# A change to a kernel

A Trainium2 kernel in raw Bass. Each change is traced through the code before it is run; then its result is given, and at the end why.

## The inputs

From the reference program:

~~~python
D_MODEL = 2048
BATCH = 1
SEQ = 256
DEPTH = 1
N_Q_HEADS = 16
N_KV_HEADS = 4
Q_GROUP = N_Q_HEADS // N_KV_HEADS
HEAD_DIM = 128
WINDOW = 128
BLOCK = 128
ATTN_WIDTH = N_Q_HEADS * HEAD_DIM
KV_WIDTH = N_KV_HEADS * HEAD_DIM
SSM_WIDTH = D_MODEL // 2
SSM_GROUP = 16
SSM_GROUPS = SSM_WIDTH // SSM_GROUP
SSM_STATE = 64
DT_MIN = 1e-3
DT_MAX = 1e-1
PEER_HEADS = 8
N_KEYS = 128
N_EXPERTS = N_KEYS * N_KEYS
PEER_QDIM = 256
PEER_HALF = PEER_QDIM // 2
PEER_TOPK = 16
PEER_TOKEN_BLOCK = 128
RMS_EPS = 1e-6
IN_WIDTH = ATTN_WIDTH + 2 * KV_WIDTH + SSM_WIDTH + 2 * D_MODEL
IN_SPLITS = (ATTN_WIDTH, ATTN_WIDTH + KV_WIDTH, ATTN_WIDTH + 2 * KV_WIDTH,
             ATTN_WIDTH + 2 * KV_WIDTH + SSM_WIDTH,
             ATTN_WIDTH + 2 * KV_WIDTH + SSM_WIDTH + D_MODEL)
MIX_WIDTH = D_MODEL
ATTN_WIDTH_2 = MIX_WIDTH // 2
REC_WIDTH = MIX_WIDTH - ATTN_WIDTH_2
N_ATTN_HEADS = 8
V_HEAD_DIM = ATTN_WIDTH_2 // N_ATTN_HEADS
QK_NOPE_DIM = 128
QK_ROPE_DIM = 64
Q_BLOCK = 128
def setup_inputs(seed=0):
    out = dict(first_inputs(seed))
    for name, value in second_inputs(seed + 1).items():
        if name != "x":
            out[name + "_2"] = value
    return out
def setup_inputs(seed=0):
    import zlib
    import numpy as np
    out = dict(_drawn_inputs(seed))
    spreads = {}
    factors = {'mix_norm_g': 3.569,
     'q_norm_g': 6.414,
     'k_norm_g': 6.442,
     'attn_sink': 3.943,
     'ssm_a_re': 64.0,
     'q_norm_g_2': 2.703,
     'k_head_norm_g_2': 2.68,
     'b_rgate_2': 6.192,
     'b_igate_2': 2.901,
     'ffn_norm_g_2': 7.547,
     'ssm_b_re': 2.902,
     'ssm_b_im': 2.893,
     'ssm_c_re': 2.805,
     'ssm_c_im': 2.923,
     'ffn_norm_g': 4.398,
     'conv_b_2': 3.257,
     'attn_out_norm_g_2': 2.903,
     'rec_out_norm_g_2': 2.909}
    for name, (base, spread) in spreads.items():
        noise = np.random.default_rng([zlib.crc32(name.encode()), seed]).standard_normal(out[name].shape)
        drawn = base * np.exp(spread * noise) if base else spread * noise
        out[name] = __import__('jax').numpy.asarray(drawn.astype(out[name].dtype))
    for name, factor in factors.items():
        out[name] = (out[name] * factor).astype(out[name].dtype)
    return out
~~~

## The kernel

This version passes the check below. Parts that the changes do not touch are left out, as marked.

~~~python
from contextlib import ExitStack
import numpy as np
import concourse.bass as bass
from concourse import mybir
F32 = mybir.dt.float32
I32 = mybir.dt.int32
U32 = mybir.dt.uint32
ALU = mybir.AluOpType
ACT = mybir.ActivationFunctionType
AX = mybir.AxisListType.X
ds = bass.ds
P = 128
T = 256
NT = T // P
D = 2048
KD = D // P
SLOTS = 8
SLOT = 2048
KS = 4
EPS = 1e-6
# ... lines 21 to 28 left out
NKEY, TOPK, PH = 128, 16, 8
# ... lines 30 to 34 left out
DENSE = 32
SKIP = 32768
Q_LORA, KV_LORA, ROPE, NH2 = 512, 256, 64, 8
NOPE = 128
QKD = NOPE + ROPE
W_C = Q_LORA + KV_LORA + ROPE
# ... lines 41 to 46 left out
R_U, R_QKV, R_GATE, R_GLU, R_AO, R_WO, R_PQ = 0, 1, 4, 8, 10, 12, 14
R_IN2, R_MID, R_WO2, R_PQ2 = 16, 19, 20, 22
B_U, B_QKV, B_GLU, B_AO, B_WO, B_PQ = 0, 1, 8, 12, 14, 16
B_IN2, B_UQ, B_WO2, B_PQ2 = 20, 23, 27, 31
# ... lines 51 to 54 left out
def uses(b, r):
    return r + MORE_USES[b] if isinstance(r, int) and r >= R_IN2 else r
# ... lines 57 to 61 left out
        self.eng, self.sem, self.n = eng, sem, 0
# ... lines 63 to 66 left out
    def wait(self, upto=None):
# ... lines 68 to 70 left out
    def link(self, ins):
        self.add(ins)
        self.wait()
# ... lines 74 to 83 left out
def turned_at(n):
    u, g = divmod(n, GRP)
    return 2 * u + g // 8 if u and g % 8 == 7 and 2 * u + g // 8 < UNITS else None
GATE_T = 8
# ... lines 88 to 97 stand in the diff
        def sb(name, cols, dt=F32):
            return ctx.enter_context(nc.sbuf_tensor(name, [P, cols], dt))
        def sem(name):
            return ctx.enter_context(nc.semaphore(name))
        wring = sb("wring", SLOTS * SLOT)
        big = sb("big", SLOTS * SLOT)
        xs = sb("xs", NT * D)
# ... lines 105 to 111 stand in the diff
        h = hs[:, :].rearrange("p (t c) -> p t c", t=NT)
        hT = ht[:, :].rearrange("p (k n) -> p k n", k=KD)
# ... lines 114 to 117 left out
        ident = cn[:, 0:128]
# ... lines 119 to 126 left out
        stat = cn[:, 602:634]
        iota16 = cn[:, 128:144]
        ones_c = cn[:, 636:637]
        par = cn[:, 640:752]
        tok_mod = cn[:, 752:760]
# ... lines 132 to 149 stand in the diff
        tb_evac = sem("tb_evac")
        dve = sem("dve_steps")
# ... lines 152 to 191 left out
        x_ready = sem("x_ready")
# ... lines 193 to 213 left out
        acc_used = sem("row_sums_used")
# ... lines 215 to 219 left out
        du_evac = sem("dense_up_evacuated")
# ... lines 221 to 230 left out
        par_loaded = sem("par_loaded")
# ... lines 232 to 238 stand in the diff
        c_rms = sem("latent_rms")
# ... lines 240 to 244 left out
        lru_act = sem("lru_activated")
# ... lines 246 to 255 stand in the diff
        s2_done = sem("scores2_done")
# ... lines 257 to 268 left out
        gain = sc[:, 0:D]
# ... lines 270 to 298 left out
        NB = 3
# ... lines 300 to 374 left out
        msq2, rms2, rs2 = sm2[:, 0:34], sm2[:, 34:66], sm2[:, 66:98]
# ... lines 376 to 389 left out
        def _(sp):
            def fill(b, src, r):
                if not (isinstance(r, int) and r == 0):
                    sp.wait_ge(wused[b], uses(b, r))
                n = src.shape[1] * src.shape[2]
                dst = wslot[:, b, 0:n].rearrange("p (k n) -> p k n", k=src.shape[1])
                sp.dma_start(dst, src).then_inc(wfull[b], 16)
            def fill_round(w, r, col):
                for b in range(SLOTS):
# ... lines 399 to 405 stand in the diff
            with sp.Fori(0, 4) as i:
                fill_round(w_in, i + R_GATE, i * 1024 + 4096)
            with sp.Fori(0, 2) as i:
                for b in range(SLOTS):
# ... lines 410 to 472 left out
        def _(pool):
# ... lines 474 to 527 left out
            def fetch(layer, m, table, index):
                slot_free(layer, m)
                pool.indirect_dma_start(
                    out=gslot[:, m % RING, :], out_offset=None, in_=table[0],
# ... lines 532 to 538 stand in the diff
                                  allow_small_or_imprecise_dtypes=True))
                st.link(pool.affine_select(out=below, in_=below, compare_op=ALU.is_gt, fill=0.0, base=0,
                                           pattern=[[-1, P]], channel_multiplier=1))
                pool.sem_inc(pop_const, 1)
# ... lines 543 to 558 left out
            pool.wait_ge(x_ready, 16)
            for i in range(ROPE // 2):
# ... lines 561 to 573 stand in the diff
        def _(pe):
            def dense_slot(b, r, lhs, used, kt=KD, w_cols=512):
                g, per = b // 4, kt // KS
                if b % per == 0 and used is not None:
                    pe.wait_ge(pair_evac[g if per == 4 else (b // 2) % 2], used)
                pair = g if per == 4 else (b // 2) % 2
                pe.wait_ge(wfull[b], uses(b, r) * 16 + 16)
                for kk in range(KS):
                    k = (b % per) * KS + kk
                    for t in range(NT):
                        mm = pe.matmul(dense_bank[2 * pair + t][:, 0:w_cols], lhs[:, k, t * P:(t + 1) * P],
                                       wslot[:, b, kk * w_cols:(kk + 1) * w_cols], start=(k == 0),
                                       stop=(k == kt - 1))
                mm.then_inc(wused[b], 1)
            def dense_slot_T(b, r, rhs, used):
# ... lines 589 to 592 left out
                for kk in range(KS):
                    k = (b % 4) * KS + kk
                    for c in range(4):
                        mm = pe.matmul(dense_bank[2 * g + c // 2][:, (c % 2) * T:(c % 2 + 1) * T],
# ... lines 597 to 599 left out
            batches = [0]
            def transpose_tiles(src, ready, level):
                for t in range(NT):
                    pe.wait_ge(ready, level + t + 1)
                    for kk in range(4):
                        n = batches[0]
                        if n >= 2:
                            pe.wait_ge(tb_evac, n - 1)
                        for j in range(4):
                            c = (kk * 4 + j) * P
# ... lines 610 to 624 stand in the diff
            tr.then_inc(sp_t, 1)
            def b_times_u(k, m):
                pe.wait_ge(bu_used, k * 8 + 2 * m + 2)
                for part in range(2):
                    for s in (2 * m, 2 * m + 1):
                        q, d = q_and_d(s)
                        rows = slice(32 * q, 32 * q + 32)
                        mm = pe.matmul(mb[s % 2][:, part * T:(part + 1) * T], b_t[rows, d, part, :],
# ... lines 633 to 739 left out
            with pe.Fori(0, 2) as i:
                for b in range(SLOTS):
# ... lines 742 to 753 stand in the diff
                tr.then_inc(keys_t, 1)
            def key_scores(layer, b_pq, i):
                pe.wait_ge(pair_evac[i % 4 // 2], 2 * b_pq + 2 * (i // 4) + i % 2 + 1)
# ... lines 757 to 759 left out
                for t in range(NT):
                    mm = pe.matmul(mb[i % 2][:, t * P:(t + 1) * P], pqT[:, i % 3, t * P:(t + 1) * P],
                                   keyT[i // PH][:, i % PH, :], start=True, stop=True)
                mm.then_inc(sk_done, 1)
            def sum_squares(layer, part):
                pe.wait_ge(pop_dve, 5 * layer + part + 1)
                for t in range(NT):
                    for hd in range(4 * part, 4 * part + 4):
                        mm = pe.matmul(tb[0][:, 0:P], ones_m, squares[:, t, hd, :], start=(part == t == hd == 0),
# ... lines 769 to 771 left out
            def turn_sums(layer):
                pe.wait_ge(pop_dve, 5 * layer + 3)
                pe.transpose(tb[1][:, 0:P], pop, ident).then_inc(pop_pe, 1)
            def list_product(layer):
                pe.wait_ge(pop_dve, 5 * layer + 4)
                pe.matmul(tb[1][:, P:P + DENSE], ones_m, sub(rHT), start=True, stop=True).then_inc(pop_pe, 1)
            def turn_early(n):
                pe.wait_ge(spread_ready, n + 1)
                pe.matmul(tb[0][:, 256:256 + GRP], sub(rCA)[:, 0:P], tok_div, start=True, stop=True).then_inc(turned, 1)
            def query_chunk(layer, r_pq, b_pq, i):
                b, r = query_slot(i, r_pq)
# ... lines 783 to 799 stand in the diff
                        sum_squares(layer, 0)
                    elif (i, part) == (8, 2):
                        sum_squares(layer, 1)
                    elif (i, part) == (9, 1):
                        turn_sums(layer)
                    elif (i, part) == (9, 3):
                        list_product(layer)
# ... lines 807 to 814 stand in the diff
                pe.wait_ge(sk_evac, CHUNKS * (layer + 1))
            def down_quarter(layer, i):
                r, part = divmod(i, 4)
                bank = dense_out[r // 2 % 2]
                if part == 0:
                    pe.wait_ge(sdn_full[r % 2], 16 * (layer * (DENSE // 2) + r // 2 + 1))
                    if r % 2 == 0 and r >= 4:
                        pe.wait_ge(dd_evac, layer * (DENSE // 2) + r // 2 - 1)
                for k in range(4 * part, 4 * part + 4):
                    mm = pe.matmul(bank[:, (r % 2) * T:(r % 2 + 1) * T], sdn[:, r % 2, k * P:(k + 1) * P], hT[:, k, :],
# ... lines 825 to 889 left out
            def expert_products(layer):
# ... lines 891 to 894 left out
                for u in range(UNITS + 1):
                    for g in range(GRP):
# ... lines 897 to 909 left out
                        for i in range(quarter_at(n), quarter_at(n + 1)):
# ... lines 911 to 916 stand in the diff
                pe.wait_ge(gates_loaded, 32)
                pe.wait_ge(xc_ready, 1)
                for hh in range(NH2):
                    if hh >= 2:
                        pe.wait_ge(gate_act, 2 * (hh - 1))
                    for g in range(2):
# ... lines 923 to 934 stand in the diff
                if b == 4:
                    lru_gates()
                dense_slot_T(b, R_IN2 + 2, hT, 2 * (B_IN2 + 2))
            pe.wait_ge(c_ready, 1)
            for t in range(NT):
                for n_tr, lo in ((4, 0), (2, 4)):
                    n = batches[0]
                    pe.wait_ge(tb_evac, n - 1)
# ... lines 943 to 974 left out
            with pe.Fori(0, NH2 // 2) as i2:
# ... lines 976 to 998 left out
                for e in range(2):
# ... lines 1000 to 1002 left out
                    for n, (t, key) in enumerate(((0, 0), (1, 0), (1, 1))):
                        mm = pe.matmul(dense_bank[e][:, t * P:(t + 1) * P], head_v[e][:, key, :],
                                       prob2T[e][:, n * P:(n + 1) * P], start=(n == 0), stop=(n != 1),
                                       skip_group_check=True)
                    mm.then_inc(o2_done, 1)
            for b in (6, 7):
# ... lines 1009 to 1026 stand in the diff
                        n = batches[0]
                        act.wait_ge(tb_filled, n + 1)
                        act.activation(hT[:, kk * 4:(kk + 1) * 4, t * P:(t + 1) * P],
# ... lines 1030 to 1042 stand in the diff
            act.dma_start(step2, a["ssm_log_step"].rearrange("l d (g two) -> (l d g) two",
# ... lines 1044 to 1114 left out
            def attention_head(j, g, r, used):
# ... lines 1116 to 1144 left out
                act.wait_ge(glu_used, used)
                for t in range(NT):
                    act.activation(glu_sg[:, t, :], dense_bank[2 + t][:, :], ACT.Sigmoid).then_inc(pair_evac[1], 1)
# ... lines 1148 to 1151 left out
            evac_tiles()
            def peer_soft(u, b):
# ... lines 1154 to 1166 stand in the diff
                                   tb[n % 2][:, :], ACT.Copy).then_inc(keys_evac, 1)
                for i in range(CHUNKS):
                    b, r = query_slot(i, r_pq)
                    act.wait_ge(wused[b], r + 1)
                    if i >= 3:
                        act.wait_ge(sk_done, CHUNKS * layer + i - 2)
                    act.activation(pqT[:, i % 3, :], dense_bank[i % 4][:, 0:T], ACT.Copy).then_inc(
                        pair_evac[i % 4 // 2], 1)
                    act.wait_ge(sk_done, CHUNKS * layer + i + 1)
                    act.activation(score_of[:, :, i % PH, i // PH, :],
                                   mb[i % 2][:, 0:T].rearrange("p (t c) -> p t c", t=NT), ACT.Copy).then_inc(sk_evac, 1)
                    if i in (9, 10):
                        peer_soft(layer * UNITS + i - 9, i - 9)
# ... lines 1180 to 1208 left out
            def peer_units(layer):
                base = layer * UNITS
                for u in range(UNITS):
                    for k in range(TOPK):
# ... lines 1213 to 1218 left out
                            copy_gates(layer, gate_batch_at(n) // 2)
# ... lines 1220 to 1229 stand in the diff
                src = (a[name][0].rearrange("j (k p) -> (j k) p", p=P) if name == "conv_w_2"
                       else a[name][0].rearrange("(k p) -> k p", p=P))
# ... lines 1232 to 1244 stand in the diff
            act.activation(trig, ang, ACT.Sin, scale=TWO_PI_BELOW).then_inc(trig_ready, 1)
# ... lines 1246 to 1248 left out
            act.activation(lp[:, 8:16], lp[:, 0:8], ACT.Exp, scale=-1.0).then_inc(lam_act, 1)
# ... lines 1250 to 1252 left out
            act.wait_ge(c_msq, 1)
# ... lines 1254 to 1292 left out
            def up_evac(b):
                act.wait_ge(wused[b], uses(b, R_MID) + 1)
                dst, col = (q2f, b * 512) if b < 3 else (kv2f, (b - 3) * 512)
                for t in range(NT):
                    act.activation(dst[:, t, col:col + 512], dense_bank[2 * (b % 2) + t][:, :],
                                   ACT.Copy).then_inc(pair_evac[b % 2], 1)
# ... lines 1299 to 1305 left out
            act.wait_ge(pair_evac[1], 2 * B_WO2 - 2)
# ... lines 1307 to 1314 stand in the diff
                for e in range(2):
                    j = i2 * 2 + e
                    act.wait_ge(o2_done, j + 1)
                    hj = ds(j, 1)
# ... lines 1319 to 1329 left out
                for e in range(2):
                    j = i2 * 2 + e
                    act.wait_ge(nm2_ready, j + 3)
                    for t, (lo, hi) in enumerate(tile_keys):
                        act.activation(prob2[e][:, lo:hi], prob2[e][:, lo:hi], ACT.Exp, bias=att[e][0][:, t:t + 1],
                                       accum_out=att[e][1][:, t:t + 1]).then_inc(p2_exp, 1)
                for e in range(2):
                    j = i2 * 2 + e
                    act.wait_ge(pt2_done, j + 1)
# ... lines 1339 to 1345 stand in the diff
            st = Steps(v, dve)
            v.sem_inc(bu_used, 2)
            v.sem_inc(de_ready, 2)
            v.sem_inc(y_evac, 1)
# ... lines 1350 to 1369 stand in the diff
            v.wait_ge(ssm_loaded, 48)
# ... lines 1371 to 1547 left out
            with v.Fori(0, 2) as i:
                for g in range(2):
                    v.wait_ge(wused[4 * g + 3], i + R_AO + 1)
                    for t in range(NT):
                        m = proj[:, t, ds(i * 1024 + (C_GA + g * 512), 512)]
                        v.tensor_tensor(m, dense_bank[2 * g + t][:, :], m, ALU.mult).then_inc(pair_evac[g], 1)
                    v.wait_ge(pair_evac[g], i * 2 + (2 * B_AO + 2))
                    for t in range(NT):
                        m = proj[:, t, ds(i * 1024 + (C_GA + g * 512), 512)]
                        gb = proj[:, t, ds(i * 1024 + (C_GB + g * 512), 512)]
                        st.add(v.tensor_tensor(m, m, gb, ALU.add))
                    st.wait()
# ... lines 1560 to 1576 stand in the diff
                c = 16 * s
# ... lines 1578 to 1717 left out
            def take_gates(layer, b):
                v.wait_ge(gate_done, layer * GRP + b + 1)
                if b == 0:
                    v.wait_ge(dd_evac, (layer + 1) * (DENSE // 2))
                w = dense_w[:, :, b * 16:(b + 1) * 16]
                v.tensor_tensor(w, gate_bank[:, 0:16 * DENSE].rearrange("p (n r) -> p r n", r=DENSE), w,
# ... lines 1724 to 1730 stand in the diff
                rank_keys(layer)
# ... lines 1732 to 1740 left out
                for u in range(UNITS + 1):
                    for k in range(TOPK):
# ... lines 1743 to 1769 left out
                            add_row_sums(layer, 0, 3)
# ... lines 1771 to 1788 stand in the diff
                st.add(v.tensor_scalar(a0[:, t, :], inv_freq, pos_f[:, t:t + 1], None, ALU.mult))
# ... lines 1790 to 1869 left out
            def branch_mean(n):
                v.wait_ge(sums_done, 2 * n + 1)
                v.tensor_scalar(stat[:, 24 + 2 * n:26 + 2 * n], mb[0][:, 0:2], 1.0 / REC, EPS, ALU.mult,
                                ALU.add).then_inc(sums_done, 1)
# ... lines 1874 to 1886 stand in the diff
            branch_mean(0)
            q2f = big[:, 5760:8832]
            rope_k = c2[:, :, Q_LORA + KV_LORA:W_C]
# ... lines 1890 to 1896 left out
            st.add(v.tensor_reduce(msq2[:, 16:32], qk2_sq[:, 0:2048].rearrange("p (r c) -> p r c", c=NOPE), AX,
                                   ALU.add))
# ... lines 1899 to 1906 stand in the diff
            st.link(v.tensor_tensor(q_rows, q_rows, rs2[:, 0:16].unsqueeze(2).broadcast_to([P, 16, QKD]), ALU.mult))
# ... lines 1908 to 1925 left out
            for (p, q_, op, lo) in ((k1, k2, ALU.subtract, 0), (k2, k1, ALU.add, half)):
                st.add(v.tensor_tensor(u0, p, trig[:, 1], ALU.mult))
                st.link(v.tensor_tensor(u1, q_, trig[:, 0], ALU.mult))
                st.link(v.tensor_tensor(krr[:, :, lo:lo + half], u0, u1, op))
            v.tensor_tensor(krh, krr.unsqueeze(2).broadcast_to([P, NT, NH2, ROPE]),
                            rs2[:, 16:32].rearrange("p (t h) -> p t h", t=NT).unsqueeze(3)
# ... lines 1932 to 1938 stand in the diff
            with v.Fori(0, NH2 // 2) as i2:
# ... lines 1940 to 1954 left out
                for e in range(2):
                    j = i2 * 2 + e
                    v.wait_ge(o2_done, j + 3)
                    v.tensor_copy(hT[:, ds(j, 1), :].rearrange("p a n -> p (a n)"),
                                  dense_bank[e][:, 0:T]).then_inc(o2_evac, 1)
# ... lines 1960 to 1962 left out
            branch_to_x(0, 3)
            branch_mean(1)
# ... lines 1965 to 1976 stand in the diff
# ... lines 1977 to 1996 left out
~~~

## The check

Each version is built for the chip and then run in the instruction-level simulator with its race detector on. The run must end, and the outputs must be finite and agree with the reference within bounds. A version can fail by a data race, a semaphore race, a deadlock, NaN or inf, wrong values, a read of memory that it has not written, or a refusal by the build. The simulator fills memory that was never written with NaN and refuses most reads of bytes that still belong to an earlier tile.

## Change 1, to the kernel above

~~~diff
--- before.py
+++ after.py
@@ -88,10 +88,11 @@
 GATE_N = P // GATE_T
 GATE_AT = {101 + 2 * i: i for i in range(GATE_N)} | {136 + 2 * i: GATE_N + i for i in range(GATE_N)}
 FIRST_UP = 169
+NORM_2 = 269
 def gate_batch_at(n):
     return GATE_AT.get(n)
 def up_part_at(n):
-    return min(max(n - FIRST_UP, 0) * 3 // 2, 4 * DENSE)
+    return min(max(n - FIRST_UP, 0) * 4 // 3, 4 * DENSE)
 def two_blocks(nc, a, out):
     ctx = ExitStack()
     with ctx:
@@ -105,7 +106,7 @@
         hs = sb("hs", NT * D)
         ht = sb("ht", KD * T)
         sc = sb("sc", 7168)
-        cn = sb("cn", 912)
+        cn = sb("cn", 976)
         wslot = wring[:, :].rearrange("p (s c) -> p s c", s=SLOTS)
         gslot = big[:, :].rearrange("p (s c) -> p s c", s=SLOTS)
         x = xs[:, :].rearrange("p (t c) -> p t c", t=NT)
@@ -132,18 +133,23 @@
         tok_div = cn[:, 760:776]
         col_mask = cn[:, 776:904].rearrange("p (r c) -> p r c", r=4)
         row_a = cn[:, 904:912]
+        gain_cols = cn[:, 912:976]
+        gain_rows = sc[0:64, 2048:2176]
         psum = [ctx.enter_context(nc.psum_tensor(f"bank{i}", [P, 512], F32)) for i in range(8)]
         dense_bank = psum[0:4]
         tb = psum[4:6]
         mb = psum[6:8]
-        x_loaded = sem("x_loaded")
+        x_loaded = [sem(f"x_loaded{t}") for t in range(NT)]
         small_loaded = sem("small_loaded")
         wfull = [sem(f"wfull{b}") for b in range(SLOTS)]
         wused = [sem(f"wused{b}") for b in range(SLOTS)]
         pair_evac = [sem(f"pair_evac{g}") for g in range(2)]
         consts_ready = sem("consts_ready")
         gain_loaded = sem("gain_loaded")
-        msq_ready = sem("msq_ready")
+        gain_turned = sem("gain_turned")
+        squares_ready = sem("squares_summed")
+        diag_ready = sem("row_scales_ready")
+        tile0_done = sem("first_tile_done")
         rms_ready = sem("rms_ready")
         h_ready = sem("h_ready")
         tb_filled = sem("tb_filled")
@@ -232,7 +238,6 @@
         par_t = sem("par_transposed")
         par_ready = sem("par_ready")
         rope_loaded = sem("rope_loaded")
-        inv_ready = sem("inv_freq_ready")
         ang_ready = sem("angles_ready")
         trig_ready = sem("trig_ready")
         c_msq = sem("latent_msq")
@@ -246,10 +251,7 @@
         lru_dve = sem("lru_elementwise")
         lam_act = sem("lambda_exp")
         lam_dve = sem("lambda_decay")
-        qk2_msq = sem("qk2_msq")
-        qk2_rms = sem("qk2_rms")
         qk2_ready = sem("qk2_ready")
-        causal_ready = sem("causal_ready")
         hd_copied = sem("head_copied")
         hd_t = sem("head_transposed")
         hd_tevac = sem("head_t_evacuated")
@@ -399,7 +401,7 @@
                     k = (b % 4) * KS
                     fill(b, w[:, k:k + KS, ds(col + (b // 4) * 512, 512)], r)
             for t in range(NT):
-                sp.dma_start(x[:, t, :], a["x"][0, t * P:(t + 1) * P, :]).then_inc(x_loaded, 16)
+                sp.dma_start(x[:, t, :], a["x"][0, t * P:(t + 1) * P, :]).then_inc(x_loaded[t], 16)
             fill_round(w_in, R_U, 3072)
             with sp.Fori(0, 3) as i:
                 fill_round(w_in, i + R_QKV, i * 1024)
@@ -532,7 +534,7 @@
                     in_offset=bass.IndirectOffsetOnAxis(ap=index, axis=0),
                     bounds_check=NKEY * NKEY - 1, oob_is_err=False).then_inc(row_full[m % RING], 16)
             def popularity_constants(layer):
-                pool.wait_ge(h_ready, 4 * (layer + 1))
+                pool.wait_ge(h_ready, 2 * (layer + 1))
                 st.add(pool.memset(ones_m, 1.0))
                 st.add(pool.memset(below, 1.0))
                 st.link(pool.iota(chan, pattern=[[0, 1]], base=0, channel_multiplier=1,
@@ -561,13 +563,13 @@
                 st.add(pool.memset(inv_freq[:, i:i + 1], float(
                     np.float32(ROPE_THETA) ** np.float32(-i / np.float32(ROPE // 2)))))
             st.wait()
-            pool.sem_inc(inv_ready, 1)
-            pool.wait_ge(qk2_msq, 1)
+            pool.sem_inc(consts_ready, 1)
+            pool.wait_ge(c_msq, 2)
             st.link(pool.memset(causal, 0.0))
             for lo in (0, 2 * P):
                 st.link(pool.affine_select(out=causal[:, lo:lo + P], in_=causal[:, lo:lo + P], compare_op=ALU.is_ge,
                                            fill=-HUGE, base=0, pattern=[[-1, P]], channel_multiplier=1))
-            pool.sem_inc(causal_ready, 1)
+            pool.sem_inc(consts_ready, 1)
             popularity_constants(1)
             gathers(1, a["peer_u_2"], a["peer_v_2"])
         @block.tensor
@@ -610,15 +612,49 @@
                             tr = pe.transpose(tb[n % 2][:, j * P:(j + 1) * P], src[:, t, c:c + P], ident)
                         tr.then_inc(tb_filled, 1)
                         batches[0] += 1
+            def scaled_tile(m, t, kk):
+                n = batches[0]
+                pe.wait_ge(diag_ready, 2 * m + t + 1)
+                if n >= 2:
+                    pe.wait_ge(tb_evac, n - 1)
+                for j in range(4):
+                    c = (kk * 4 + j) * P
+                    mm = pe.matmul(tb[n % 2][:, j * P:(j + 1) * P], x[:, t, c:c + P], h[:, t, 0:P], start=True,
+                                   stop=True)
+                mm.then_inc(tb_filled, 1)
+                batches[0] += 1
+            def slots_by_tile(bs, r, lhs, used, kt, bank):
+                pe.wait_ge(pair_evac[bank // 2], used)
+                for t in range(NT):
+                    for b in bs:
+                        if t == 0:
+                            pe.wait_ge(wfull[b], uses(b, r) * 16 + 16)
+                        for kk in range(KS):
+                            k = (b - bs[0]) * KS + kk
+                            mm = pe.matmul(dense_bank[bank + t][:, :], lhs[:, k, t * P:(t + 1) * P],
+                                           wslot[:, b, kk * 512:(kk + 1) * 512], start=(k == 0), stop=(k == kt - 1))
+                        if t == 0 and b == bs[-1]:
+                            mm.then_inc(tile0_done, 1)
+                        elif t:
+                            mm.then_inc(wused[b], 1)
+                            yield b - bs[0]
             pe.wait_ge(consts_ready, 1)
+            pe.wait_ge(gain_loaded, 64)
+            pe.transpose(mb[0][:, 0:64], gain_rows, ident[0:64, 0:64]).then_inc(gain_turned, 1)
             pe.sem_inc(bt_done, 1)
             pe.sem_inc(bu_done, 2)
             pe.sem_inc(y_done, 1)
             pe.sem_inc(o_done, 2)
-            transpose_tiles(h, h_ready, 0)
-            pe.wait_ge(tb_evac, 8)
+            for kk in range(4):
+                scaled_tile(0, 0, kk)
+            scaled_tile(0, 1, 0)
+            scaled_tile(0, 1, 1)
             for b in range(SLOTS):
+                if b < 4:
+                    pe.wait_ge(tb_evac, 5 + b)
                 dense_slot_T(b, R_U, hT, None)
+                if b < 2:
+                    scaled_tile(0, 1, b + 2)
             pe.wait_ge(sp_done, 1)
             for j, w in enumerate((6, 7, 8, 9)):
                 tr = pe.transpose(tb[0][:, j * 64:(j + 1) * 64], pw[w], ident[0:64, 0:64])
@@ -742,12 +778,17 @@
                     dense_slot(b, i + R_AO, hT, i * 2 + 2 * B_AO)
             transpose_tiles(proj[:, :, C_GA:C_GA + D], merged_ready, 0)
             pe.wait_ge(tb_evac, 16)
-            with pe.Fori(0, 2) as i:
-                for b in range(SLOTS):
-                    dense_slot(b, i + R_WO, hT, i * 2 + 2 * B_WO)
+            for c in range(4):
+                i, g = divmod(c, 2)
+                for s in slots_by_tile(range(4 * g, 4 * g + 4), R_WO + i, hT, 2 * (B_WO + i), KD, 2 * g):
+                    if c == 3 and s in (1, 2):
+                        scaled_tile(1, 0, 2 * s - 2)
+                        scaled_tile(1, 0, 2 * s - 1)
             def turn_keys(layer, n):
                 if n >= 2:
                     pe.wait_ge(keys_evac, 4 * layer + n - 1)
+                else:
+                    pe.wait_ge(tb_evac, batches[0] - 1 + n)
                 for j in range(4):
                     i = n * 4 + j
                     tr = pe.transpose(tb[n % 2][:, j * P:(j + 1) * P], key_n[:, i % PH, i // PH, :], ident)
@@ -783,17 +824,23 @@
                 pe.wait_ge(pair_evac[i % 4 // 2], 2 * b_pq + (2 * (i // 4) + i % 2 - 1 if i >= 4 else 0))
                 pe.wait_ge(wfull[b], 16 * r + 16)
                 for part in range(4):
+                    if i == 0:
+                        pe.wait_ge(tb_evac, batches[0] - (1, 1, 1, 0)[part])
                     for k in range(4 * part, 4 * part + 4):
                         mm = pe.matmul(dense_bank[i % 4][:, 0:T], wslot[:, b, k * P:(k + 1) * P], hT[:, k, :],
                                        start=(k == 0), stop=(k == KD - 1))
                     if part == 3:
                         mm.then_inc(wused[b], 1)
-                    if i == 0:
-                        if part == 0:
+                    if i == 0 and part < 2:
+                        scaled_tile(2 * layer + 1, 1, part + 2)
+                    elif i == 0:
+                        if part == 2:
                             pe.wait_ge(keys_loaded, 32 * (layer + 1))
-                        turn_keys(layer, part)
+                        turn_keys(layer, part - 2)
                     elif part == 0:
                         key_scores(layer, b_pq, i - 1)
+                    elif i == 1 and part < 3:
+                        turn_keys(layer, part + 1)
                     elif (i, part) == (6, 1):
                         pe.wait_ge(keys_evac, 4 * layer + 4)
                         pe.wait_ge(pop_const, layer + 1)
@@ -807,8 +854,8 @@
                     elif i in (11, 13) and part == 2:
                         turn_early(layer * UNITS + i // 2 - 5)
             def peer_scores(layer, r_pq, b_pq):
-                transpose_tiles(h, h_ready, 2 + 4 * layer)
-                pe.wait_ge(tb_evac, batches[0])
+                scaled_tile(2 * layer + 1, 1, 0)
+                scaled_tile(2 * layer + 1, 1, 1)
                 for i in range(CHUNKS):
                     query_chunk(layer, r_pq, b_pq, i)
                 key_scores(layer, b_pq, CHUNKS - 1)
@@ -911,6 +958,11 @@
                             down_quarter(layer, i)
                         for i in range(up_part_at(n), up_part_at(n + 1)):
                             up_part(layer, i)
+                        if layer == 0 and n in (NORM_2, NORM_2 + 1):
+                            if n == NORM_2:
+                                pe.wait_ge(du_evac, 8)
+                            scaled_tile(2, 0, 2 * (n - NORM_2))
+                            scaled_tile(2, 0, 2 * (n - NORM_2) + 1)
             peer_scores(0, R_PQ, B_PQ)
             expert_products(0)
             def lru_gates():
@@ -923,12 +975,29 @@
                         mm = pe.matmul(mb[hh % 2][:, g * T:(g + 1) * T], w_gates[:, g, hh, :], xcT[:, hh, :],
                                        start=(g == 0), stop=True, skip_group_check=True)
                     mm.then_inc(gate_mm, 1)
+            def in2_tile(t, g):
+                cols = 512 if g == 0 else W_C - 512
+                for b in range(4 * g, 4 * g + 4):
+                    pe.wait_ge(wfull[b], uses(b, R_IN2) * 16 + 16)
+                    for kk in range(KS):
+                        k = (b - 4 * g) * KS + kk
+                        mm = pe.matmul(dense_bank[2 * g + t][:, 0:cols], hT[:, k, t * P:(t + 1) * P],
+                                       wslot[:, b, kk * cols:(kk + 1) * cols], start=(k == 0), stop=(k == KD - 1))
+                    if t:
+                        mm.then_inc(wused[b], 1)
+            pe.wait_ge(tb_evac, batches[0])
+            pe.wait_ge(acc_used, 20)
+            in2_tile(0, 0)
+            pe.wait_ge(acc_used, 32)
+            in2_tile(0, 1)
+            for kk in range(4):
+                scaled_tile(2, 1, kk)
             pe.wait_ge(par_loaded, 16 * 7)
             pe.transpose(mb[0][:, 0:80], par_rows, ident[0:80, 0:80]).then_inc(par_t, 1)
-            transpose_tiles(h, h_ready, 4)
             pe.wait_ge(tb_evac, batches[0])
-            for b in range(SLOTS):
-                dense_slot(b, R_IN2, hT, 2 * B_IN2, w_cols=512 if b < 4 else W_C - 512)
+            for g in range(2):
+                pe.wait_ge(pair_evac[g], 2 * B_IN2)
+                in2_tile(1, g)
             for b in range(SLOTS):
                 dense_slot_T(b, R_IN2 + 1, hT, 2 * (B_IN2 + 1))
             for b in range(SLOTS):
@@ -1009,18 +1078,28 @@
                 dense_slot(b, R_WO2, hT[:, 8:16, :], 2 * B_WO2 + 2, kt=8)
             branch_sums(att_sq, 2)
             pe.wait_ge(mixed_ready, 2)
-            for b in range(SLOTS):
-                dense_slot(b, R_WO2 + 1, hT, 2 * B_WO2 + 4 + (b // 4) * 2, kt=8)
+            for c in range(4):
+                for s in slots_by_tile(range(2 * c, 2 * c + 2), R_WO2 + 1, hT, 2 * B_WO2 + 4 + (c // 2) * 2, 8,
+                                       2 * (c % 2)):
+                    if c == 3 and s == 0:
+                        for kk in range(4):
+                            scaled_tile(3, 0, kk)
             peer_scores(1, R_PQ2, B_PQ2)
             expert_products(1)
         @block.scalar
         def _(act):
             st = Steps(act, acs)
+            batches = [0]
             def norm_rms(m):
                 for t in range(NT):
-                    act.wait_ge(msq_ready, 2 * m + t + 1)
-                    act.activation(stat[:, 4 + t:5 + t], stat[:, 2 + t:3 + t], ACT.Sqrt).then_inc(rms_ready, 1)
-            batches = [0]
+                    if m == 0 and t == 1:
+                        act.wait_ge(x_loaded[1], 16)
+                        st.link(act.activation(h[:, 1, :], x[:, 1, :], ACT.Square, accum_out=stat[:, 1:2]))
+                    else:
+                        act.wait_ge(squares_ready, 2 * m + t + (m == 0))
+                    act.activation(stat[:, 4 + t:5 + t], stat[:, t:t + 1], ACT.Sqrt, scale=1.0 / D,
+                                   bias=stat[:, 8 + t:9 + t]).then_inc(rms_ready, 1)
+                batches[0] += 8
             def evac_tiles():
                 for t in range(NT):
                     for kk in range(4):
@@ -1030,13 +1109,14 @@
                                        tb[n % 2][:, :].rearrange("p (k n) -> p k n", k=4),
                                        ACT.Copy).then_inc(tb_evac, 1)
                         batches[0] += 1
-            act.dma_start(gain, a["mix_norm_g"][0].partition_broadcast(P)).then_inc(gain_loaded, 16)
+            for m, name in enumerate(("mix_norm_g", "ffn_norm_g", "mix_norm_g_2", "ffn_norm_g_2")):
+                act.dma_start(gain_rows[16 * m:16 * m + 16, :],
+                              a[name][0].rearrange("(k p) -> k p", p=P)).then_inc(gain_loaded, 16)
             act.dma_start(ssm_d, a["ssm_d"][0].rearrange("(k p) -> p k", p=P),
                           allow_slow_non_contiguous=True).then_inc(small_loaded, 16)
             act.dma_start(sink, a["attn_sink"][0].partition_broadcast(P)).then_inc(small_loaded, 16)
             act.sem_inc(bt_evac, 1)
             norm_rms(0)
-            evac_tiles()
             for dst, name in ((pw[0], "ssm_a_re"), (pw[1], "ssm_a_im")):
                 act.dma_start(dst, a[name].rearrange("l d (g two) n -> (l d g) (two n)",
                                                      two=2)).then_inc(ssm_loaded, 16)
@@ -1154,13 +1234,11 @@
                 act.wait_ge(topk_v, u + 1)
                 act.activation(sub(rGT)[:, b * TOPK:(b + 1) * TOPK], sub(rTP)[:, b * TOPK:(b + 1) * TOPK], ACT.Exp,
                                bias=sub(rSS)[:, b:b + 1], accum_out=sub(rSS)[:, 2 + b:3 + b]).then_inc(topk_e, 1)
-            def peer_head(layer, g, keys, r_pq, gain_after):
-                act.wait_ge(x_ready, gain_after)
+            def peer_head(layer, g, keys, r_pq):
                 act.dma_start(gain, g.partition_broadcast(P)).then_inc(gain_loaded, 16)
                 for s in range(2):
                     act.dma_start(key_n[:, :, s, :], keys[s].rearrange("h k d -> k h d")).then_inc(keys_loaded, 16)
                 norm_rms(1 + 2 * layer)
-                evac_tiles()
                 for n in range(4):
                     act.wait_ge(keys_t, 4 * layer + n + 1)
                     act.activation(keyT[n // 2][:, n % 2 * 4:n % 2 * 4 + 4, :].rearrange("p j c -> p (j c)"),
@@ -1220,10 +1298,8 @@
                         if gate_batch_at(n + 1) is not None:
                             second_one_hots(layer, gate_batch_at(n + 1))
                     row_gelu(base + u, u % 2)
-            peer_head(0, a["ffn_norm_g"][0], (a["peer_sub_keys_1"][0], a["peer_sub_keys_2"][0]), R_PQ, 8)
+            peer_head(0, a["ffn_norm_g"][0], (a["peer_sub_keys_1"][0], a["peer_sub_keys_2"][0]), R_PQ)
             peer_units(0)
-            act.wait_ge(x_ready, 16)
-            act.dma_start(gain, a["mix_norm_g_2"][0].partition_broadcast(P)).then_inc(gain_loaded, 16)
             rows = 0
             for name in ("conv_w_2", "conv_b_2", "b_rgate_2", "b_igate_2", "lru_lambda_2", "attn_out_norm_g_2",
                          "rec_out_norm_g_2"):
@@ -1232,13 +1308,14 @@
                 n = src.shape[0]
                 act.dma_start(par_rows[rows:rows + n, :], src).then_inc(par_loaded, 16)
                 rows += n
+            norm_rms(2)
+            act.wait_ge(x_ready, 16)
             for dst, name in ((g_cq, "q_norm_g_2"), (g_ckv, "kv_norm_g_2"), (g_qh, "q_head_norm_g_2"),
                               (g_kh, "k_head_norm_g_2")):
                 act.dma_start(dst, a[name][0].partition_broadcast(P)).then_inc(rope_loaded, 16)
             act.dma_start(pos_i, a["positions_2"][0].rearrange("(t p) -> p t", p=P),
                           allow_slow_non_contiguous=True).then_inc(rope_loaded, 16)
-            norm_rms(2)
-            evac_tiles()
+            act.wait_ge(tb_evac, batches[0])
             for g, name in enumerate(("w_rgate_2", "w_igate_2")):
                 act.dma_start(w_gates[:, g], a[name][0].rearrange("h i j -> i h j")).then_inc(gates_loaded, 16)
             act.wait_ge(ang_ready, 1)
@@ -1307,8 +1384,8 @@
             act.sem_inc(pair_evac[1], 2)
             act.wait_ge(sums_done, 2)
             act.activation(stat[:, 28:30], stat[:, 24:26], ACT.Sqrt).then_inc(branch_rms, 1)
-            act.wait_ge(qk2_msq, 1)
-            act.activation(rms2, msq2[:, 0:32], ACT.Sqrt).then_inc(qk2_rms, 1)
+            act.wait_ge(c_msq, 2)
+            act.activation(rms2, msq2[:, 0:32], ACT.Sqrt).then_inc(c_rms, 1)
             act.wait_ge(qk2_ready, 1)
             act.sem_inc(hd_tevac, 2)
             with act.Fori(0, NH2 // 2) as i2:
@@ -1339,7 +1416,7 @@
                     act.activation(prob2T[e], tb[e][:, 0:W_S], ACT.Copy).then_inc(pt2_evac, 1)
             act.wait_ge(sums_done, 4)
             act.activation(stat[:, 30:32], stat[:, 26:28], ACT.Sqrt).then_inc(branch_rms, 1)
-            peer_head(1, a["ffn_norm_g_2"][0], (a["peer_keys_1_2"][0], a["peer_keys_2_2"][0]), R_PQ2, 24)
+            peer_head(1, a["ffn_norm_g_2"][0], (a["peer_keys_1_2"][0], a["peer_keys_2_2"][0]), R_PQ2)
             peer_units(1)
         @block.vector
         def _(v):
@@ -1350,20 +1427,44 @@
             v.sem_inc(nmax_ready, 2)
             v.sem_inc(o_evac, 2)
             v.sem_inc(glu_used, 2)
-            def norm(m):
+            batches = [0]
+            def add_eps():
                 for t in range(NT):
-                    st.link(v.tensor_tensor_reduce(h[:, t, :], x[:, t, :], x[:, t, :], 1.0, 0.0, ALU.mult, ALU.add,
-                                                   stat[:, t:t + 1]))
-                    v.tensor_scalar(stat[:, 2 + t:3 + t], stat[:, t:t + 1], 1.0 / D, EPS, ALU.mult,
-                                    ALU.add).then_inc(msq_ready, 1)
-                v.wait_ge(gain_loaded, 16 * (m + 1))
+                    st.link(v.tensor_scalar(stat[:, 8 + t:9 + t], ones_c, EPS, None, ALU.mult))
+            def squares_of(t, lo, hi):
+                return v.tensor_tensor_reduce(h[:, t, lo:hi], x[:, t, lo:hi], x[:, t, lo:hi], 1.0, 0.0, ALU.mult, ALU.add,
+                                              stat[:, t:t + 1])
+            def first_squares():
                 for t in range(NT):
-                    v.wait_ge(rms_ready, 2 * m + t + 1)
-                    st.link(v.reciprocal(stat[:, 6 + t:7 + t], stat[:, 4 + t:5 + t]))
-                    v.scalar_tensor_tensor(h[:, t, :], x[:, t, :], stat[:, 6 + t:7 + t], gain, ALU.mult,
-                                           ALU.mult).then_inc(h_ready, 1)
-            v.wait_ge(x_loaded, 32)
-            norm(0)
+                    st.link(squares_of(t, 0, 1536))
+                    st.link(v.tensor_scalar(stat[:, 8 + t:9 + t], stat[:, t:t + 1], 1.0 / D, EPS, ALU.mult, ALU.add))
+            def row_scales(m, t):
+                v.wait_ge(rms_ready, 2 * m + t + 1)
+                st.link(v.reciprocal(stat[:, 6 + t:7 + t], stat[:, 4 + t:5 + t]))
+                v.tensor_scalar(h[:, t, 0:P], ident, stat[:, 6 + t:7 + t], None, ALU.mult).then_inc(diag_ready, 1)
+            def take_tile(m, t):
+                for kk in range(4):
+                    n, col = batches[0], 16 * m + 4 * kk
+                    v.wait_ge(tb_filled, n + 1)
+                    v.tensor_tensor(hT[:, kk * 4:(kk + 1) * 4, t * P:(t + 1) * P],
+                                    tb[n % 2][:, :].rearrange("p (k n) -> p k n", k=4),
+                                    gain_cols[:, col:col + 4].unsqueeze(2).broadcast_to([P, 4, P]),
+                                    ALU.mult).then_inc(tb_evac, 1)
+                    batches[0] += 1
+            def normed(layer, t):
+                v.wait_ge(gain_loaded, 16 * (5 + layer))
+                v.scalar_tensor_tensor(h[:, t, :], x[:, t, :], stat[:, 6 + t:7 + t], gain, ALU.mult,
+                                       ALU.mult).then_inc(h_ready, 1)
+            v.wait_ge(consts_ready, 1)
+            add_eps()
+            v.wait_ge(gain_turned, 1)
+            st.link(v.tensor_copy(gain_cols, mb[0][:, 0:64]))
+            v.wait_ge(x_loaded[0], 16)
+            squares_of(0, 0, D).then_inc(squares_ready, 1)
+            row_scales(0, 0)
+            take_tile(0, 0)
+            row_scales(0, 1)
+            take_tile(0, 1)
             a_re, a_im = pw[0], pw[1]
             bcast = lambda i: step2.unsqueeze(2).broadcast_to([64, 2, 64])
             v.wait_ge(sp_act, 1)
@@ -1560,17 +1661,27 @@
                 v.sem_inc(turn_over, 1)
                 st.clear()
             v.sem_inc(merged_ready, 2)
-            def add_to_x(r):
-                with v.Fori(0, 2) as i:
-                    for g in range(2):
-                        v.wait_ge(wused[4 * g + 3], i + r + 1)
-                        for t in range(NT):
-                            xc = x[:, t, ds(i * 1024 + g * 512, 512)]
-                            v.tensor_tensor(xc, dense_bank[2 * g + t][:, :], xc, ALU.add).then_inc(pair_evac[g], 1)
-            add_to_x(R_WO)
-            for g in range(2):
-                v.wait_ge(pair_evac[g], 2 * B_PQ)
-            v.sem_inc(x_ready, 8)
+            def piece_to_x(c, t):
+                i, g = divmod(c, 2)
+                if t == 0:
+                    v.wait_ge(tile0_done, c + 1)
+                else:
+                    v.wait_ge(wused[4 * g + 3], R_WO + i + 1)
+                xc = x[:, t, c * 512:(c + 1) * 512]
+                v.tensor_tensor(xc, dense_bank[2 * g + t][:, :], xc, ALU.add).then_inc(pair_evac[g], 1)
+                v.wait_ge(pair_evac[g], 2 * (B_WO + i) + t + 1)
+            def pieces_and_norm(layer, piece):
+                for c in range(3):
+                    for t in range(NT):
+                        piece(c, t)
+                first_squares()
+                for t in range(NT):
+                    piece(3, t)
+                    squares_of(t, 1536, D).then_inc(squares_ready, 1)
+                    row_scales(2 * layer + 1, t)
+                    take_tile(2 * layer + 1, t)
+                    normed(layer, t)
+            pieces_and_norm(0, piece_to_x)
             def choose_keys(layer, u, s):
                 val, iu = sub(rV), usub(rIU)
                 src, alt = kscore[:, u * 256 + s * P:u * 256 + (s + 1) * P], sub(rW2)[:, s * P:(s + 1) * P]
@@ -1724,7 +1835,9 @@
                                 ALU.mult).then_inc(gate_evac, 1)
             def peer_units(layer):
                 base = layer * UNITS
-                v.wait_ge(h_ready, 4 * (layer + 1))
+                if layer == 0:
+                    add_eps()
+                v.wait_ge(h_ready, 2 * (layer + 1))
                 choose_keys(layer, 0, 0)
                 square_scores(layer, 0)
                 square_scores(layer, 1)
@@ -1771,18 +1884,24 @@
                         for c in range(4):
                             if up_part_at(n - 1) < DENSE * (c + 1) <= up_part_at(n):
                                 add_dense(layer, c)
+                        if layer == 0 and n == NORM_2 - 1:
+                            squares_of(0, 0, D).then_inc(squares_ready, 1)
+                            row_scales(2, 0)
+                        elif layer == 0 and n == NORM_2 + 1:
+                            take_tile(2, 0)
                     if u < UNITS:
                         spread_weights(base + u, u)
                     st.clear()
                 add_row_sums(layer, 1, 3)
                 v.wait_ge(x_rows, 32 * (layer + 1))
                 v.wait_ge(x_dense, 8 * (layer + 1))
-            norm(1)
             peer_units(0)
-            v.sem_inc(x_ready, 8)
-            norm(2)
+            v.sem_inc(x_ready, 16)
+            squares_of(1, 0, D).then_inc(squares_ready, 1)
+            row_scales(2, 1)
+            take_tile(2, 1)
             v.wait_ge(rope_loaded, 16 * 5)
-            v.wait_ge(inv_ready, 1)
+            v.wait_ge(consts_ready, 2)
             st.link(v.tensor_copy(pos_f, pos_i))
             a0, a1, n0 = ang[:, 0], ang[:, 1], rnd[:, 0]
             for t in range(NT):
@@ -1874,13 +1993,21 @@
             def branch_rs(n):
                 v.wait_ge(branch_rms, n + 1)
                 st.link(v.reciprocal(stat[:, 24 + 2 * n:26 + 2 * n], stat[:, 28 + 2 * n:30 + 2 * n]))
+            def branch_piece(n, c, t):
+                if n and t == 0:
+                    v.wait_ge(tile0_done, 5 + c)
+                else:
+                    v.wait_ge(wused[2 * c + 1], uses(2 * c + 1, R_WO2) + n + 1)
+                xc = x[:, t, c * 512:(c + 1) * 512]
+                v.scalar_tensor_tensor(xc, dense_bank[2 * (c % 2) + t][:, :],
+                                       stat[:, 24 + 2 * n + t:25 + 2 * n + t], xc, ALU.mult,
+                                       ALU.add).then_inc(pair_evac[c % 2], 1)
             def branch_to_x(n, c):
-                v.wait_ge(wused[2 * c + 1], uses(2 * c + 1, R_WO2) + n + 1)
                 for t in range(NT):
-                    xc = x[:, t, c * 512:(c + 1) * 512]
-                    v.scalar_tensor_tensor(xc, dense_bank[2 * (c % 2) + t][:, :],
-                                           stat[:, 24 + 2 * n + t:25 + 2 * n + t], xc, ALU.mult,
-                                           ALU.add).then_inc(pair_evac[c % 2], 1)
+                    branch_piece(n, c, t)
+            def second_piece(c, t):
+                branch_piece(1, c, t)
+                v.wait_ge(pair_evac[c % 2], 2 * B_WO2 + 4 + 2 * (c // 2) + t + 1)
             gain_branch(recT, rec_sq, 0)
             v.wait_ge(pair_evac[0], 2 * B_WO2)
             v.wait_ge(pair_evac[1], 2 * B_WO2)
@@ -1899,8 +2026,8 @@
             st.link(v.tensor_reduce(msq2[:, 32:34], krr, AX, ALU.add))
             mk = msq2[:, 16:32].rearrange("p (t h) -> p t h", t=NT)
             st.link(v.tensor_tensor(mk, mk, msq2[:, 32:34].unsqueeze(2).broadcast_to([P, NT, NH2]), ALU.add))
-            v.tensor_scalar(msq2[:, 0:32], msq2[:, 0:32], 1.0 / QKD, EPS, ALU.mult, ALU.add).then_inc(qk2_msq, 1)
-            v.wait_ge(qk2_rms, 1)
+            v.tensor_scalar(msq2[:, 0:32], msq2[:, 0:32], 1.0 / QKD, EPS, ALU.mult, ALU.add).then_inc(c_msq, 1)
+            v.wait_ge(c_rms, 2)
             st.add(v.tensor_scalar(g_qh, g_qh, float(QKD ** -0.5), None, ALU.mult))
             st.link(v.reciprocal(rs2, rms2))
             q_rows = q2.rearrange("p t h c -> p (t h) c")
@@ -1932,7 +2059,7 @@
                             .broadcast_to([P, NT, NH2, ROPE]), ALU.mult).then_inc(qk2_ready, 1)
             branch_to_x(0, 1)
             branch_to_x(0, 2)
-            v.wait_ge(causal_ready, 1)
+            v.wait_ge(consts_ready, 3)
             v.sem_inc(nm2_ready, 2)
             v.sem_inc(o2_evac, 2)
             st.clear()
@@ -1965,12 +2092,7 @@
             branch_rs(1)
             v.wait_ge(pair_evac[0], 2 * B_WO2 + 4)
             v.wait_ge(pair_evac[1], 2 * B_WO2 + 4)
-            for c in range(4):
-                branch_to_x(1, c)
-            for g in range(2):
-                v.wait_ge(pair_evac[g], 2 * B_PQ2)
-            v.sem_inc(x_ready, 8)
-            norm(3)
+            pieces_and_norm(1, second_piece)
             peer_units(1)
 def kernel(**inputs):
     import concourse.bacc as _bacc
~~~

### Trace

1. The hunks, in order.
- Constants: `NORM_2 = 269`; `up_part_at` slope goes from 3/2 to 4/3. `cn` grows from 912 to 976 columns, for `gain_cols`. `gain_rows` is `sc[0:64, 2048:2176]`.
- Semaphores: `x_loaded` is split in two. `gain_turned`, `squares_ready`, `diag_ready` and `tile0_done` are new. `msq_ready`, `inv_ready`, `qk2_msq`, `qk2_rms` and `causal_ready` go, their work moving to `consts_ready`, `c_msq` and `c_rms`.
- SP and Pool: per-tile x loads, `h_ready` at 2 per layer, `consts_ready` raised again.
- PE: `scaled_tile` computes x.T times a diagonal in `h[:, t, 0:P]` into `tb[n % 2]`. `slots_by_tile`, `in2_tile`, `turn_keys` and `query_chunk` are rearranged.
- Scalar: `norm_rms` works from raw sums and adds 8 to its own `batches`. Its `evac_tiles()` calls for the norms go, and so do the `x_ready` waits before the gain loads.
- Vector: its own `batches = [0]`, `take_tile`, `row_scales`, `normed`, `pieces_and_norm`, and norm 2 started inside the expert loop.

2. Space: `cn` gains 64 columns × 4 B = 256 B per partition. The growth is small. `cn[:, 912:976]` starts where `row_a` (904:912) ends, so there is no overlap.

3. Gains at the start. Four DMAs of 16 rows each fill rows 0 to 63 of `gain_rows`. PE waits `gain_loaded` 64, which is all of them, so mixed partial completions do no harm. The transpose writes `mb[0][:, 0:64]` and raises `gain_turned`, on which vector waits before its copy. Column 16*m + k then holds the gain of k-block k, matching `col = 16 * m + 4 * kk`.

4. Norm 0, square sums. Scalar t=0 waits `squares_ready` 1, raised by `squares_of(0, 0, D)`. The bias `stat[:, 8:10]` was written and linked before that. For t=1 scalar waits `x_loaded[1]`, squares into `h[:, 1, :]` and links. Vector writes the diagonal in tile 1 only after `rms_ready` 2, so that overwrite is ordered. Counts for later norms are 2m+t: 2 and 3 for m=1, 4 and 5 for m=2. The increments come in the same order, so these counts agree.

5. Norm 0, transposes. PE issues n=0..5, and n=6 and 7 after `dense_slot_T` 0 and 1. Vector waits `tb_filled` 1 through 8 and reads `tb[0], tb[1], ...`. Slot b < 4 needs block kk=b of tile 1, which is batch 4+b, evacuated at 5+b; the wait is `tb_evac, 5 + b`. This is exact. After it PE, scalar and vector all hold batches = 8: scalar through `batches[0] += 8`, vector through eight `take_tile` steps.

6. Which engine moves batches 8 to 15? PE runs `transpose_tiles(proj[:, :, C_GA:C_GA + D], merged_ready, 0)`, two tiles by four, each with `tr.then_inc(tb_filled, 1)` and `batches[0] += 1`. It then waits `tb_evac` 16. The reader is scalar: the `evac_tiles()` just before `peer_soft` is kept, and it waits `tb_filled, n + 1` for n=8..15. Afterwards PE is at 16, scalar at 16, `tb_filled` at 16 and `tb_evac` at 16.

7. Is vector's counter carried over those eight? Vector's `batches = [0]` is itself an added line, and its only update in any added vector line is the `+= 1` in `take_tile`. The left-out parts are unchanged by the diff, so they have no reason to touch a list that did not exist in this function. It stays at 8.

8. Norm 1 run by hand. `pieces_and_norm(0, piece_to_x)`: after piece (3, 0), `squares_of(0, 1536, D)` raises `squares_ready` to 2. Scalar gives `rms_ready` 3. `row_scales(1, 0)` writes the diagonal and raises `diag_ready` to 3. PE in `scaled_tile(1, 0, 0)` has n=16: it waits `diag_ready` 3 and `tb_evac` 15 (already 16), then writes `tb[0]` and raises `tb_filled` to 17.
Vector in `take_tile(1, 0)` has n=8 and waits `tb_filled` 9. The value has been 16 since the merged transposes, so the wait holds nothing. Vector reads `tb[0]` for its gain product while PE's four matmuls into the same bank are being released by the very same `diag_ready`. For kk=1..3 the waits are 10, 11 and 12, also met. No printed line makes vector wait for 17 to 20.

9. Could another wait order the pair? PE's matmuls depend on `diag_ready` 3, the last thing vector does before the read, so they cannot have finished earlier. Between the two vector has only the useless wait. The Trainium skill's page "PSUM — Partial Sum Buffer" states that a TensorE write and a VectorE read on the same bank and quadrant at once is a collision and that readers mostly get wrong data. This access is exactly that, unordered in both directions.

10. What follows. The early `tb_evac` increments let PE overwrite banks that were not really consumed. `normed(0, 0)` waits only for the gain DMA and rewrites `h[:, 0, :]`, including the diagonal `h[:, 0, 0:P]`, which PE may still be reading. That is a second unordered pair. hT would hold stale merged data as well, so values would be wrong if the run went on. The counter would also trail at norms 2 and 3, the latter by the latent batches too.

11. Remaining places. `in2_tile(0, 0)` waits `acc_used` 20 and `in2_tile(0, 1)` waits 32; the lines that raise it are left out. `up_part_at` reaches 128 at n=265 (96*4/3), before vector's squares at n=268. Whether `x_rows` and `x_dense` are completed before `squares_of(0, 0, D)` lies in left-out lines. The `c_msq` 2 and `c_rms` 2 pairs are raised and waited in matching order. `consts_ready` rises only on Pool in the printed lines, with waits at 1, 2 and 3.

12. Weighing. Norm 0 appears sound. The first failure met is at norm 1: vector's read of `tb[0]` is not ordered with PE's write, on every schedule, because the required count was passed long before. No deadlock comes ahead of it, since the waits are too low rather than too high. Wrong values would be the later symptom. The forecast is a data race on the transpose bank, with the detector reporting it first.

Verdict before the run: it fails with a data race (chance of passing: 4 in 100).

### Result

The version failed with a data race.

~~~text
RaceCondition: Single-core race (core 0)
WRITE(hs) without proper synchronization with prior op WRITE(hs) which is DVE instruction #1185, but this WRITE is only synchronized with DVE instructions through #1184.
Prior Instruction I-22422 : DVE TensorScalarPtr wait:S[dve_steps]>=5 out=[dt.float32@hs_set:[[4096, 128], [1, 128]]] in=[dt.float32@cn_set:[[976, 128], [1, 128]], dt.float32@cn_set+608:[[976, 128], [1, 1]]] op0=AluOpType.mult reverse0=False op1=AluOpType.bypass reverse1=False apply_transpose=False is_tensor_scalar_addr=False is_scalar_tensor_tensor=False is_tensor_tensor_scan=False negate_second_output=False  update:S[row_scales_ready]++1
Current Instruction I-22432 : DVE TensorScalarPtr wait:S[gain_loaded]>=80 out=[dt.float32@hs_set:[[4096, 128], [1, 2048]]] in=[dt.float32@xs_set:[[4096, 128], [1, 2048]], dt.float32@cn_set+608:[[976, 128], [1, 1]], dt.float32@sc_set:[[7168, 128], [1, 2048]]] op0=AluOpType.mult reverse0=False op1=AluOpType.mult reverse1=False apply_transpose=False is_tensor_scalar_addr=False is_scalar_tensor_tensor=True is_tensor_tensor_scan=False negate_second_output=False  update:S[h_ready]++1
~~~

## Trying a fix

Steps 7, 8 and 10 found this. I-22422 is the diagonal of `row_scales(1, 0)`, DVE #1185; I-22432, waiting `gain_loaded` 80, is `normed(0, 0)`. `take_tile(1, 0)` needs `tb_filled` 17 to 20, not 9 to 12. Norm 3 likely also misses four latent batches (two tiles, two groups).

~~~diff
--- before.py
+++ after.py
@@ -1672,4 +1672,5 @@
                 v.wait_ge(pair_evac[g], 2 * (B_WO + i) + t + 1)
             def pieces_and_norm(layer, piece):
+                batches[0] += (8, 4)[layer]
                 for c in range(3):
                     for t in range(NT):
~~~

Vector enters norm 1 at 16, norm 2 at 24 and norm 3 at 36, as PE does. Waiting for `tb_filled` 20 follows matmuls that waited for `diag_ready` 3, so both writes to h are ordered. The 4 rests on the printed loop of the latents; a further batch in left-out PE lines would spoil norm 3. Faults in reuse of `gain` or in norm 2's early start, hidden so far, are the other risk. Chance of passing: 80 in 100.

The patched version deadlocked.

~~~text
DeadlockException: Deadlock detected!
simulate(): machine quiescent with 18 timeline(s) still parked — deadlock:
  core 0 I-11648: parked on SemWait { wait: SyncWait { sync_type: semaphore, id: 119, ant_name: Some("pair_evac0"), wait_mode: sem_ge_imm, wait_value: Some(33), wait_reg: None }, receive_overhead_ns: 12 }
  core 0 I-19360: parked on SemWait { wait: SyncWait { sync_type: semaphore, id: 174, ant_name: Some("keys_transposed"), wait_mode: sem_ge_imm, wait_value: Some(3), wait_reg: None }, receive_overhead_ns: 8 }
  core 0 I-19362: parked on DeviceAcquire { device: Engine { engine: Activation, component: WAIT_STAGE }, role: OTHER, parts: DeviceParts { mask: 65535, mode: 0 } }
  core 0 I-19364: parked on DeviceAcquire { device: Engine { engine: Activation, component: WAIT_STAGE }, role: OTHER, parts: DeviceParts { mask: 65535, mode: 0 } }
[cut]
~~~

### A second try, on top of the first

The race is gone; a deadlock that it hid shows. PE is parked on `pair_evac0` 33: `key_scores(0, B_PQ, 0)` waits 2 * 16 + 1, in chunk 1 at part 0. Scalar raises that count only in its `CHUNKS` loop, after evacuating all four key batches, and it is parked on `keys_transposed` 3. Change 1 moved `turn_keys` 2 and 3 from chunk 0 to parts 1 and 2 of chunk 1, behind `key_scores`, so each engine waits for the other. The list printed is cut, but these two waits close the circle. Layer 1 runs the same code. A repair can turn batches 2 and 3 before the first `key_scores`. That keeps scalar's order, and holds even if a left-out line of `key_scores` asks for all the keys; reordering scalar might not.

~~~diff
--- before.py
+++ after.py
@@ -839,7 +839,8 @@
                         turn_keys(layer, part - 2)
                     elif part == 0:
+                        if i == 1:
+                            turn_keys(layer, 2)
+                            turn_keys(layer, 3)
                         key_scores(layer, b_pq, i - 1)
-                    elif i == 1 and part < 3:
-                        turn_keys(layer, part + 1)
                     elif (i, part) == (6, 1):
                         pe.wait_ge(keys_evac, 4 * layer + 4)
~~~

`turn_keys` 2 and 3 wait only for `keys_evac` 1 and 2, which scalar raises after `keys_t` 1 and 2, both already issued. Scalar then reaches `keys_t` 4 and raises `pair_evac[0]` to 33. The bank order is unchanged, since each turn still waits for its bank's last evacuation. Norm 2's start at n = 268, the early load of `gain` in layer 1 and the latent count of 4 have not been reached, and any of them may still fail. Chance of passing: 76 in 100.

The patched version passed the check.

The second run shows no race, and the last confirms the key order in both layers. The patched version was not run on a chip. Both patches cure their faults. Norm 3's 4 was tested only together with the key order; it rests partly on a guess, since the increment of `batches[0]` in the latent loop is left out. The patch gives up the query matmuls that change 1 put between `turn_keys` 2 and 3.

## Why change 1 failed

A vector write over bytes of an earlier vector write needs that write's completion shown by a wait or an explicit drain; the message reports a pair without it. Before the change the first write of `h` in each norm was linked, and scalar took the printed transposes with a single counter. With vector's counter corrected, PE's completed matmuls carry the order, and the runs accept that without a further wait.

The second fault's rule: an engine may not wait for a count that its partner raises only after work that the waiting engine issues later. Before the change all four key batches were turned in chunk 0, ahead of the first `key_scores`.

A chip would be harmed by the first fault (not run): by the code vector may read old `tb` data and overwrite the diagonal before PE reads it, and the Trainium skill's page "PSUM — Partial Sum Buffer" says that colliding TensorE writes and VectorE reads give an error and mostly wrong data.

The trace in hindsight. Steps 7 and 8 decided it. Step 10 came near the message with `h[:, 0, 0:P]`, but paired PE's read with the write; the message pairs two vector writes. Step 12 is false in "a data race on the transpose bank, with the detector reporting it first": the report is WRITE(hs) against WRITE(hs). Step 1 is false for `msq_ready`: its work goes to `squares_ready`, not to `consts_ready`, `c_msq` or `c_rms`. The slip had no part in the failure.

Step 11, "Remaining places", missed the deadlock between `key_scores` and `turn_keys`, which the second run then reported. Both of its sides are in printed lines. Its `acc_used` and `x_rows` doubts rest on left-out lines; the pass of the patched version raised no objection there.

To carry over. When evacuation of a shared transpose ring moves partly to another engine, advance each engine's own batch counter over the batches others handle, and check that each wait asks for a count that includes the batch it guards; a wait that is already met is wrong only if that batch is not among those counted. When work is moved later in one engine's order, check that no earlier wait of that engine needs a partner that is itself waiting for the moved work.
